# A change to a kernel

A Trainium2 kernel in raw Bass. Each change is traced through the code before it is run; then its result is given, and at the end why.

## The inputs

From the reference program:

~~~python
D_MODEL = 1024
BATCH = 1
SEQ = 512
DEPTH = 2
N_A_LAYERS = DEPTH // 2
N_B_LAYERS = DEPTH - N_A_LAYERS
GLA_HEADS = 4
GLA_DK = D_MODEL // 2 // GLA_HEADS
GLA_DV = D_MODEL // GLA_HEADS
GLA_GATE_RANK = 16
GLA_GATE_NORM = 16.0
GLA_CHUNK = 64
FOX_HEADS = 16
FOX_DH = D_MODEL // FOX_HEADS
FOX_BLOCK = 128
N_EXPERTS = 16
N_GROUPS = 4
EXPERTS_PER_GROUP = N_EXPERTS // N_GROUPS
TOP_K = 2
D_EXPERT = D_MODEL // 2
ALPHA = float((2 * DEPTH) ** 0.25)
BETA = float((8 * DEPTH) ** -0.25)
LN_EPS = 1e-5
RMS_EPS = 1e-6
kernel_name = "yoco_gla_fox_grouped_moe_deepnorm"
_drawn_inputs = setup_inputs
def setup_inputs(seed: int = 0) -> dict:
    key = jax.random.key(seed)
    ks = jax.random.split(key, 24)
    def nrm(k, shape, scale):
        return jax.random.normal(k, shape, jnp.float32) * scale
    HK = GLA_HEADS * GLA_DK
    HV = GLA_HEADS * GLA_DV
    FD = FOX_HEADS * FOX_DH
    s_in = D_MODEL ** -0.5
    x = nrm(ks[0], (BATCH, SEQ, D_MODEL), 1.0)
    gla_w_in = jnp.concatenate([
        nrm(ks[1], (N_A_LAYERS, D_MODEL, 2 * HK), s_in),
        nrm(ks[2], (N_A_LAYERS, D_MODEL, HV), s_in * BETA),
        nrm(ks[3], (N_A_LAYERS, D_MODEL, HV + GLA_GATE_RANK), s_in),
    ], axis=-1)
    gla_w_gk = nrm(ks[4], (N_A_LAYERS, GLA_GATE_RANK, HK), GLA_GATE_RANK ** -0.5)
    gla_b_gk = nrm(ks[5], (N_A_LAYERS, HK), 0.1)
    gla_norm_g = 1.0 + nrm(ks[6], (N_A_LAYERS, GLA_DV), 0.02)
    gla_w_out = nrm(ks[7], (N_A_LAYERS, HV, D_MODEL), (HV ** -0.5) * BETA)
    kv_w = jnp.concatenate([
        nrm(ks[8], (D_MODEL, FD), s_in),
        nrm(ks[9], (D_MODEL, FD), s_in * BETA),
        nrm(ks[10], (D_MODEL, FOX_HEADS), s_in),
    ], axis=-1)
    forget_bias = jax.random.uniform(ks[11], (FOX_HEADS,), jnp.float32, minval=1.0, maxval=4.0)
    fox_w_qg = nrm(ks[12], (N_B_LAYERS, D_MODEL, 2 * FD), s_in)
    fox_w_out = nrm(ks[13], (N_B_LAYERS, FD, D_MODEL), (FD ** -0.5) * BETA)
    router_w = nrm(ks[14], (D_MODEL, N_EXPERTS), s_in)
    router_bias = nrm(ks[15], (N_EXPERTS,), 0.01)
    moe_w_gate = nrm(ks[16], (DEPTH, N_EXPERTS, D_MODEL, D_EXPERT), s_in)
    moe_w_up = nrm(ks[17], (DEPTH, N_EXPERTS, D_MODEL, D_EXPERT), s_in)
    moe_w_down = nrm(ks[18], (DEPTH, N_EXPERTS, D_EXPERT, D_MODEL), (D_EXPERT ** -0.5) * BETA)
    ln_g = 1.0 + nrm(ks[19], (DEPTH, 2, D_MODEL), 0.02)
    ln_b = nrm(ks[20], (DEPTH, 2, D_MODEL), 0.02)
    return {"x": x, "gla_w_in": gla_w_in, "gla_w_gk": gla_w_gk, "gla_b_gk": gla_b_gk,
            "gla_norm_g": gla_norm_g, "gla_w_out": gla_w_out, "kv_w": kv_w,
            "forget_bias": forget_bias, "fox_w_qg": fox_w_qg, "fox_w_out": fox_w_out,
            "router_w": router_w, "router_bias": router_bias, "moe_w_gate": moe_w_gate,
            "moe_w_up": moe_w_up, "moe_w_down": moe_w_down, "ln_g": ln_g, "ln_b": ln_b}
def setup_inputs(seed=0):
    import zlib
    import numpy as np
    out = dict(_drawn_inputs(seed))
    spreads = {}
    factors = {'gla_norm_g': 2.938}
    for name, (base, spread) in spreads.items():
        noise = np.random.default_rng([zlib.crc32(name.encode()), seed]).standard_normal(out[name].shape)
        drawn = base * np.exp(spread * noise) if base else spread * noise
        out[name] = __import__('jax').numpy.asarray(drawn.astype(out[name].dtype))
    for name, factor in factors.items():
        out[name] = (out[name] * factor).astype(out[name].dtype)
    return out
~~~

## The kernel

This version passes the check below. Parts that the changes do not touch are left out, as marked.

~~~python
from contextlib import ExitStack
import concourse.bass as bass
from concourse import mybir
F32 = mybir.dt.float32
F32R = mybir.dt.float32r
BF16 = mybir.dt.bfloat16
I32 = mybir.dt.int32
U32 = mybir.dt.uint32
ALU = mybir.AluOpType
ACT = mybir.ActivationFunctionType
AX = mybir.AxisListType
P = 128
BANK = 512
class Steps:
    def __init__(self, sem):
        self.sem, self.n = sem, 0
    def mark(self, ins):
        self.n += 1
        ins.then_inc(self.sem, 1)
    def settle(self, eng):
        eng.wait_ge(self.sem, self.n)
def yoco_trunk(nc, x, gla_w_in, gla_w_gk, gla_b_gk, gla_norm_g, gla_w_out, kv_w, forget_bias, fox_w_qg,
               fox_w_out, router_w, router_bias, moe_w_gate, moe_w_up, moe_w_down, ln_g, ln_b, out):
    _, S, D = x.shape
    DEPTH, E, _, DE = moe_w_gate.shape
    RANK, HK = gla_w_gk.shape[1:]
    DV = gla_norm_g.shape[1]
    HV = gla_w_out.shape[1]
    H_A = HV // DV
    DK = HK // H_A
    H_B = forget_bias.shape[0]
    DH = fox_w_out.shape[1] // H_B
    CH = 64
    GROUPS = 4
    EPG = E // GROUPS
    T = S // P
    TABLES = 6
# ... lines 38 to 43 stand in the diff
    NEG = -1e37
    LOW = -3e38
    assert DEPTH == 2 and T == 4 and K == 8 and DK == P and S == BANK and DE == BANK and DH == 64
    h_rows = nc.dram_tensor("h_rows", [S, D], F32).ap()
    cum_rows = nc.dram_tensor("cum_rows", [16, S], F32).ap()
    sum_rows = nc.dram_tensor("sum_rows", [S, D], F32).ap()
    RING, PAIRED = 6, 5
    CHUNKS = 4
    GLA_PIECES = 8
    FOX_PIECES = 10
    gla0, fox0 = 0, GLA_PIECES
# ... lines 55 to 60 left out
            seen[2 * p_ % PAIRED] += 1
            landed.append(seen[2 * p_ % PAIRED])
    HALF = K * BANK // 2
# ... lines 64 to 70 stand in the diff
            turns += [("gate", e_), ("up", e_)]
        if e_ >= 1:
            turns.append(("down", e_ - 1))
# ... lines 74 to 79 left out
    def mix_piece(n):
        L, p = (0, n) if n < fox0 else (1, n - fox0)
        return L, p, 2 * p % PAIRED, (2 * p + 1) % PAIRED
    def released_for(n, high):
        L, p, lo_slot, hi_slot = mix_piece(n)
        if p >= (1 if high else 3):
            return before_mix[L] + p - (1 if high else 2)
        return 0
    ctx = ExitStack()
    with ctx:
        def sb(name, shape, dt=F32):
            return ctx.enter_context(nc.sbuf_tensor(name, shape, dt))
        def sem(name):
            return ctx.enter_context(nc.semaphore(name))
# ... lines 94 to 96 left out
        H = sb("resid", [P, T, D])
# ... lines 98 to 111 left out
        gkf = sb("gkf", [P, K, 2, RANK], F32R)
# ... lines 113 to 121 left out
        ln_mv = sb("ln_mv", [P, T, 2])
        ln_bn = sb("ln_bn", [P, T, 2, 6])
        ln_r = sb("ln_r", [P, T, 3])
# ... lines 125 to 134 left out
        ps = ctx.enter_context(nc.psum_tensor("ps", [P, 8, BANK], F32))
        def at(off, *dims):
            n = 1
            for d in dims:
                n *= d
            v = arena[:, off:off + n]
            if len(dims) == 2:
                v = v.rearrange("p (a b) -> p a b", a=dims[0])
            if len(dims) == 3:
                v = v.rearrange("p (a b c) -> p a b c", a=dims[0], b=dims[1])
            return v
        ln_p = at(0, 2, D)
# ... lines 147 to 161 left out
        cumT = at(6144, S)
        kq = at(10240, 3, 2, S)
        o_hi = nc.alloc_sbuf_tensor_at("o_hi", [P, 8, S], F32R, offset=arena_at + 4 * 10240)[:, :, :]
        v_b = at(14336, T, D)
        o_lo = nc.alloc_sbuf_tensor_at("o_lo", [P, T, D], F32R, offset=arena_at + 4 * 14336)[:, :, :]
        rmin = at(18432, 64)
        rsum = at(18496, 64)
        rinv = at(18560, 64)
        f_log, f_tmp = rmin, rinv
        xg = at(2048, 2, D)
        Hp = at(2048, T, D)
        hid, silu = at(4096, BANK), at(4608, BANK)
        hidT, high_arena, xgT = hidT_r[:, :, :], high_r[:, :, :], xgT_r[:, :, :, :]
        yb = at(15744, 2, D)
        y_hi = nc.alloc_sbuf_tensor_at("y_hi", [P, 2, D], F32R, offset=arena_at + 4 * 15744)[:, :, :]
        y_lo = nc.alloc_sbuf_tensor_at("y_lo", [P, 2, D], F32R, offset=arena_at + 4 * 8192)[:, :, :]
# ... lines 178 to 183 stand in the diff
        spare = hT_hi[:, :, :].rearrange("p k s -> p (k s)")
        onehot = spare[:, 0:2 * BANK].rearrange("p (a n) -> p a n", a=2)
        coneh = spare[:, 2 * BANK:3 * BANK]
        info = spare[:, 3 * BANK:3 * BANK + T * E * 4].rearrange("p (t e c) -> p t e c", t=T, c=4)
        rt = [at(14656 + 64 * n, T, E) for n in range(12)]
        rs = [at(14656 + 64 * 12 + 16 * n, T, GROUPS) for n in range(8)]
        rv = [at(14656 + 64 * 14 + 4 * n, T) for n in range(8)]
        total = at(14656 + 64 * 14 + 32, E)[0:1, :]
# ... lines 192 to 196 left out
        w_high, w_low = sem("w_high"), sem("w_low")
# ... lines 198 to 201 left out
        tp_done, tp_act, tp_dve = sem("tp_done"), sem("tp_act"), sem("tp_dve")
        proj_done = sem("proj_done")
        ev_act, ev_dve = sem("ev_act"), sem("ev_dve")
        dve_step, act_step, pool_step = sem("dve_step"), sem("act_step"), sem("pool_step")
# ... lines 206 to 213 left out
        lnp_loaded = sem("lnp_loaded")
        ln_stats, ln_rstd, ln_ready = sem("ln_stats"), sem("ln_rstd"), sem("ln_ready")
        ln_centred, ln_scaled = sem("ln_centred"), sem("ln_scaled")
# ... lines 217 to 227 left out
        silu_done, hid_done, y_ev = sem("silu_done"), sem("hid_done"), sem("y_ev")
        ht_done, ht_high, ht_ev, xt_high = (sem(n) for n in ("ht_done", "ht_high", "ht_ev", "xt_high"))
        c_copy, c_rank, c_hot, c_tbl, c_idx, c_gat, c_xt, c_xe = (
# ... lines 231 to 236 stand in the diff
        fl_done, fl_z, fl_ln, f_ready, cum_done, cum_ev, cum_stored = (
            sem(n) for n in ("fl_done", "fl_z", "fl_ln", "f_ready", "cum_done", "cum_ev", "cum_stored"))
        cum_put = [sem("cum_put0"), sem("cum_put1")]
# ... lines 240 to 265 left out
        U_FOX = len(units)
# ... lines 267 to 317 left out
        TP_X, TP_MIX, TP_RT, TP_L0 = 0, [1], [2, 4], 3
        def turn_bank(turn, t, kk):
            return (2 * t) % 6 + kk if turn == TP_X else kk
        def split_chunk(n, q):
            _, _, lo_slot, hi_slot = mix_piece(n)
            c = slice(q * (K * BANK // CHUNKS), (q + 1) * (K * BANK // CHUNKS))
            return ring[:, lo_slot, c], ring_r[:, hi_slot, c], ring_r[:, lo_slot, c]
# ... lines 325 to 330 left out
        def half_views(L, n):
            slot, c = half_slot(L, n)
            turn = (n % HIGH_HALVES) // 2
            high = high_arena[:, n % 2, :] if turn == 0 else ring_r[:, (4, 5)[turn - 1], c]
            return ring[:, slot, c], high, ring_r[:, slot, c]
        block = ctx.enter_context(nc.Block())
        @block.sync
        def _(sp):
            for t in range(T):
                sp.dma_start(H[:, t, :], x[0, t * P:(t + 1) * P, :]).then_inc(x_loaded[t], 16)
# ... lines 341 to 344 left out
                return w[:, c * BANK:(c + 1) * BANK].rearrange("(k p) n -> p k n", p=P)
            def straight(n0, srcs):
                for m, src in enumerate(srcs):
# ... lines 348 to 354 stand in the diff
                        sp.wait_ge(half_used, half_count(0, held[-1]))
                    if released_for(n, False):
                        sp.wait_ge(w_free, released_for(n, False))
                    load(mix_piece(n)[2], src)
            def load_sums(L):
# ... lines 360 to 362 left out
                for t in range(T):
                    sp.dma_start(H[:, t, :], sum_rows[t * P:(t + 1) * P, :]).then_inc(sums_loaded[t], 16)
            def experts(L):
                for n in range(HALVES):
# ... lines 367 to 377 left out
                    ks = src.shape[1] // 2
                    sp.dma_start(ring[:, slot, c].rearrange("p (k f) -> p k f", k=ks),
                                 src[:, h * ks:(h + 1) * ks, :]).then_inc(half_loaded[n % RAW_HALVES], 16)
# ... lines 381 to 387 left out
            for t in range(T):
                sp.wait_ge(ln_ready, 3 * T + t + 1)
                sp.dma_start(out[0][t * P:(t + 1) * P, :], H[:, t, :]).then_inc(stored, 16)
            sp.wait_ge(stored, 16 * T)
        @block.gpsimd
        def _(pool):
            own = Steps(pool_step)
            last_row = pool.to_reg(S - 1)
            n_const = [0]
            def const(ins):
                n_const[0] += 1
                ins.then_inc(consts, 1)
            def settle():
                pool.wait_ge(consts, n_const[0])
# ... lines 402 to 426 left out
            settle()
            const(pool.affine_select(out=chunk_sums[:, CH:P], in_=chunk_sums[:, CH:P], compare_op=ALU.is_ge,
                                     fill=0.0, base=-CH, pattern=[[0, P - CH]], channel_multiplier=1))
            const(pool.affine_select(out=chunk_sums[:, P:P + CH], in_=chunk_sums[:, P:P + CH],
                                     compare_op=ALU.is_gt, fill=0.0, base=CH, pattern=[[0, CH]],
                                     channel_multiplier=-1))
# ... lines 433 to 442 stand in the diff
                        inverse_deviation(N, s)
                    if s >= 1:
                        pool.wait_ge(ln_ready, N * T + s)
                        pool.dma_start(h_rows[(s - 1) * P:s * P, :], Hp[:, s - 1, :]).then_inc(h_stored, 16)
            def load_ln(N):
                L, which = divmod(N, 2)
                for m, w in enumerate((ln_g, ln_b)):
                    pool.dma_start(ln_p[:, m, :], w[L, which:which + 1, :].to_broadcast([P, D])
                                   ).then_inc(lnp_loaded, 16)
# ... lines 452 to 456 left out
            def scatter(src, rows, done):
                pool.sem_inc(moves, 1)
                pool.indirect_dma_start(out=sum_rows, out_offset=bass.IndirectOffsetOnAxis(ap=rows, axis=0),
                                        in_=src, in_offset=None, bounds_check=last_row, oob_is_err=False,
                                        compute_op=ALU.add).then_inc(done, 16)
            def experts(L):
# ... lines 463 to 509 left out
                    pool.nop()
                with pool.Else():
                    pool.nop()
# ... lines 513 to 528 stand in the diff
            pool.wait_ge(normed, 1)
            load_ln(0)
            layer_norm_rows(0)
            load_ln(1)
            experts(0)
            pool.wait_ge(ln_ready, 2 * T)
# ... lines 535 to 549 left out
        def _(pe):
            def transpose_tile(turn, t, src):
                for kk in range(2):
                    if turn != TP_X:
                        pe.wait_ge(tp_dve, 2 * (4 * turn + t) - 1 + kk)
                    elif t == T - 1:
                        pe.wait_ge(tp_dve, 1 + kk)
                    for j in range(4):
                        mm = pe.transpose(ps[:, turn_bank(turn, t, kk), j * P:(j + 1) * P],
                                          src[:, t, (4 * kk + j) * P:(4 * kk + j + 1) * P], ident[:, :])
                    mm.then_inc(tp_done, 1)
# ... lines 561 to 566 left out
            def unit(u, frees=0, ks=range(K)):
                kind, piece, blk, _ = units[u]
                if ks[0] == 0 and bank_before(u) is not None:
                    pe.wait_ge(*taken(bank_before(u)))
                o = ps[:, bank_of(u), :]
                _, _, lo_slot, hi_slot = mix_piece(piece)
                w_hi, w_lo = (ring_r[:, slot, :].rearrange("p (k n) -> p k n", k=K)
                              for slot in (hi_slot, lo_slot))
                first = u == 0 or all(x_[1] != piece for x_ in units[:u])
                for k in ks:
                    if first and k % (K // CHUNKS) == 0:
                        pe.wait_ge(w_low, CHUNKS * piece + k // (K // CHUNKS) + 1)
                    if kind in ("qa", "ka", "qb", "kb", "gb"):
                        f = slice(blk % 4 * P, (blk % 4 + 1) * P)
                        mm = products(o, (w_hi[:, k, f], w_lo[:, k, f]), hT_block(k, slice(0, S)), k)
                    elif kind == "ob":
                        t = blk[1]
                        if u == U_OUT:
                            pe.wait_ge(o_low, k + 1)
                        left = pair_high(k)[:, t * P:(t + 1) * P], o_lo[:, t, k * P:(k + 1) * P]
                        mm = products(o, left, (w_hi[:, k, :], w_lo[:, k, :]), k)
                    else:
                        t = blk[1]
                        mm = products(o, hT_block(k, slice(t * P, (t + 1) * P)), (w_hi[:, k, :], w_lo[:, k, :]), k)
                if ks[-1] == K - 1:
                    mm.then_inc(proj_done, 1)
                    if frees:
                        if u == U_FOX + T - 1:
                            pe.wait_ge(*taken(U_FOX))
                        marker(frees)
            def marker(frees):
                pe.matmul(ps[:, 7, BANK - 2:BANK], ident[:, :], ident[:, 0:2], start=True, stop=True
                          ).then_inc(w_free, frees)
            def narrow(t, w):
                n = 2 * w.shape[3]
                for k in range(K):
                    for m, part in enumerate(hT_block(k, slice(t * P, (t + 1) * P))):
                        mm = pe.matmul(ps[:, 6, t * n:(t + 1) * n], part,
                                       w[:, k, :, :].rearrange("p a n -> p (a n)"),
                                       start=k == 0 and m == 0, stop=k == K - 1 and m == 1)
                return mm
            def tail(L):
# ... lines 609 to 619 left out
                for s in range(T + 2):
                    if s < T:
                        pe.wait_ge(tp_dve, 2 * (4 * TP_MIX[L] + s + 1))
# ... lines 623 to 625 left out
            def logits(L, s):
                if s >= 2:
                    pe.wait_ge(tp_dve, 2 * (4 * TP_RT[L] + s - 1))
# ... lines 629 to 631 left out
                if 1 <= s <= T:
                    pe.wait_ge(ln_ready, 2 * L * T + s)
# ... lines 634 to 645 left out
            def experts(L):
# ... lines 647 to 664 left out
                def turn_hidden(src):
                    for k in range(KE):
                        mm = pe.transpose(ps[:, 6, k * P:(k + 1) * P], src[:, k * P:(k + 1) * P], ident[:, :])
                    return mm
                def wide(o, left, kind, e):
                    for h in range(2):
                        n = half_of(kind, e, h)
                        pe.wait_ge(half_low, half_count(L, n))
                        _, high, low = (v.rearrange("p (k f) -> p k f", k=K // 2) for v in half_views(L, n))
                        for m in range(K // 2):
                            k = h * (K // 2) + m
# ... lines 676 to 683 stand in the diff
                        for m in range(KE // 2):
                            k = h * (KE // 2) + m
                            rows = slice(k * P, (k + 1) * P)
                            for b in range(2):
                                c = slice(b * BANK, (b + 1) * BANK)
                                mm = products(ps[:, result_bank(e) + b, :], (hidden_of(e)[:, 0, rows], hidden_of(e)[:, 1, rows]),
                                              (high[:, m, c], low[:, m, c]), k, KE)
                        mm.then_inc(half_used, 1)
# ... lines 692 to 700 left out
                for e in range(E + 1):
# ... lines 702 to 705 left out
                        pe.wait_ge(gathered[(e + 1) % 2], 16 * (8 * L + (e + 1) // 2 + 1))
                        turn_rows(xg[:, (e + 1) % 2, :], xt_done)
                    if e < E:
# ... lines 709 to 723 stand in the diff
                    if e + 3 < E:
                        pe.wait_ge(hot, E * L + e + 4)
                        pe.wait_ge(tbl_ev, 2 * (E * L + e + 3))
# ... lines 727 to 729 left out
                with pe.If(most > P):
                    pe.wait_ge(y_ev, 2 * E * (L + 1))
                    pe.wait_ge(y_low, 4 * (L + 1))
                    with pe.Fori(0, E) as e:
                        n_rows = pe.value_load(counts[0:1, bass.ds(e, 1)], min_val=0, max_val=S)
                        with pe.If(n_rows > P):
                            before = pe.value_load(parts[0:1, bass.ds(e, 1)], min_val=0, max_val=6 * E + 1)
                            w_gate, w_up, w_down = (
                                ring[:, slot, :].rearrange("p (k n) -> p k n", k=k)
                                for slot, k in zip(COLD_SLOTS, (K, K, KE)))
                            with pe.Fori(0, 3) as m:
# ... lines 741 to 757 left out
                                turn_hidden(chid).then_inc(c_ht, 1)
# ... lines 759 to 797 left out
            pe.wait_ge(tp_dve, 2 * T)
# ... lines 799 to 875 left out
                    chunk_states(h, t)
                    head_output(h, t - 1)
                head_output(h, T - 1)
# ... lines 879 to 894 stand in the diff
                    pe.wait_ge(f_ready, 1)
                    for t in range(T):
                        for s in range(t + 1):
# ... lines 898 to 955 left out
        def _(act):
            own = Steps(act_step)
# ... lines 958 to 969 left out
            act.dma_start(raw[2], kv_w[:, 2 * D:].rearrange("(k p) n -> p k n", p=P)).then_inc(par_loaded, 16)
            def split_narrow(m):
# ... lines 972 to 977 left out
                act.copy((gkf, rw, gkf)[m][:, :, 0, :], raw[m]).then_inc(par_high, 1)
            def split(n, chunks=range(CHUNKS)):
                L, p, lo_slot, _ = mix_piece(n)
                for q in chunks:
                    if q == 0:
                        act.wait_ge(w_loaded[lo_slot], 16 * landed[n])
                        if released_for(n, True):
                            act.wait_ge(w_free, released_for(n, True))
                    w, high, _ = split_chunk(n, q)
                    act.copy(high, w).then_inc(w_high, 1)
            def take_tile(turn, t):
                for kk in range(2):
                    act.wait_ge(tp_done, 8 * turn + 2 * t + kk + 1)
                    act.copy(hT_hi[:, 4 * kk:4 * kk + 4, t * P:(t + 1) * P],
                             ps[:, turn_bank(turn, t, kk), :].rearrange("p (k n) -> p k n", k=4)).then_inc(tp_act, 1)
            def take(u):
# ... lines 994 to 998 left out
                if kind == "qa":
                    ins = act.copy(q_a[:, blk, :], src)
                elif kind == "va":
                    ins = act.copy(mix[:, blk[1], blk[0] * BANK:(blk[0] + 1) * BANK], src)
                elif kind == "vb":
                    ins = act.copy(v_b[:, blk[1], blk[0] * BANK:(blk[0] + 1) * BANK], src)
                elif kind == "qb":
                    if blk >= 3:
                        act.wait_ge(sc_done, 8 * (blk - 2))
                    ins = act.mul(kq[:, blk % 3, 1, :], src, -float(DH) ** -0.5)
                elif kind == "gb":
                    if blk >= 2:
                        act.wait_ge(o_gated, blk - 1)
                    ins = act.activation(gate_b[:, blk % 2, :], src, ACT.Tanh, scale=0.5)
                ins.then_inc(ev_act, 1)
            def take_normed(L):
                for t in range(T):
                    take_tile(TP_RT[L], t)
                    act.mul(dealt(H[:, t, :], K), blocks(Hp[:, t, :], K), ALPHA).then_inc(h_scaled, 1)
# ... lines 1018 to 1046 left out
            def high_half(L, n):
# ... lines 1048 to 1054 left out
                w, high, _ = half_views(L, n)
                act.copy(high, w).then_inc(half_high, 1)
            def experts(L):
# ... lines 1058 to 1068 left out
                for t in range(T):
                    act.wait_ge(h_scaled, T * L + t + 1)
                    act.dma_start(sum_rows[t * P:(t + 1) * P, :], H[:, t, :]).then_inc(sums_begun, 16)
                take_rows(0)
                def take_hidden(e):
                    act.wait_ge(ht_done, E * L + e + 1)
                    dst = xgT[:, 0, 0, 0:BANK] if e == E - 1 else hidT[:, 0, :]
                    act.copy(dst, ps[:, 6, :]).then_inc(ht_high, 1)
                for e in range(E + 1):
# ... lines 1078 to 1082 left out
                    if e < E:
                        act.wait_ge(half_used, half_count(L, half_of("gate", e, 1)))
                        if e >= 1:
                            act.wait_ge(hid_done, E * L + e)
# ... lines 1087 to 1091 left out
                    if e == E - 1:
                        high_half(L, half_of("down", e, 0))
                        take_hidden(e)
                        high_half(L, half_of("down", e, 1))
                    if e >= 1:
                        act.wait_ge(half_used, half_count(L, half_of("down", e - 1, 1)))
                        if e >= 3:
                            act.wait_ge(scattered[(e - 1) % 2], 16 * (SCATTERED // 2 * L + (e - 1) // 2))
                        dst = y_hi if e > SCATTERED else yb
                        for b in range(2):
                            act.copy(dst[:, (e - 1) % 2, b * BANK:(b + 1) * BANK], ps[:, result_bank(e - 1) + b, :]
# ... lines 1103 to 1108 stand in the diff
                    with act.Fori(0, E) as e:
                        n_rows = act.value_load(counts[0:1, bass.ds(e, 1)], min_val=0, max_val=S)
                        with act.If(n_rows > P):
                            before = act.value_load(parts[0:1, bass.ds(e, 1)], min_val=0, max_val=6 * E + 1)
                            for slot, w in zip(COLD_SLOTS, (moe_w_gate, moe_w_up, moe_w_down)):
# ... lines 1114 to 1129 left out
                            act.nop()
                        act.nop()
                    act.nop()
# ... lines 1133 to 1143 stand in the diff
                act.activation(z_t[:, t, :], ps[:, 6, :], ACT.Abs).then_inc(z_abs, 1)
            take_tile(TP_X, 0)
            take_tile(TP_X, 1)
            split_narrow(0)
            take_tile(TP_X, 2)
            take_tile(TP_X, 3)
            split(gla0)
            split(gla0 + 1)
# ... lines 1152 to 1162 left out
            for t in range(T):
                own.settle(act)
                act.activation(z_t[:, t, :], z_t[:, t, :], ACT.Ln, bias=1.0).then_inc(z_ln, 1)
# ... lines 1166 to 1170 left out
            def exps(h):
                b = h % 2
                for m in range(2):
# ... lines 1174 to 1178 left out
                    for dst, part, sign in ((e_bc, 0, 1.0), (k_inv, 0, -1.0), (k_end, 1, 1.0)):
                        act.activation(dst[:, b, cols].rearrange("p (t n) -> p t n", t=2), src[:, :, part, :],
                                       ACT.Exp, scale=sign).then_inc(bc_exp, 1)
# ... lines 1182 to 1184 left out
            own.settle(act)
            for h in range(H_A):
                if h + 1 < H_A:
                    exps(h + 1)
                for t in range(T):
# ... lines 1190 to 1194 left out
                    act.activation(squares, mix[:, t, h * DV:(h + 1) * DV], ACT.Square,
                                   accum_out=ssq[:, t * H_A + h:t * H_A + h + 1]).then_inc(sq_done, 1)
                split(gla0 + 5, range(h, h + 1))
# ... lines 1198 to 1204 stand in the diff
                    split(fox0 + 1)
            act.wait_ge(fl_z, 1)
            own.mark(act.activation(f_tmp, f_tmp, ACT.Abs))
            own.settle(act)
            own.mark(act.activation(f_tmp, f_tmp, ACT.Exp, scale=-1.0))
            own.settle(act)
            act.activation(f_tmp, f_tmp, ACT.Ln, bias=1.0).then_inc(fl_ln, 1)
            for p in range(2):
                for t in range(T):
                    take(U_FOX + T * p + t)
# ... lines 1215 to 1217 left out
                split(fox0 + 2 + p)
# ... lines 1219 to 1225 left out
            for s in range(STEPS + 3):
# ... lines 1227 to 1243 left out
                if s < STEPS:
                    w = (s % T + 1) * P
                    for a in range(2):
                        g = 2 * s + a
                        act.wait_ge(sc_min, g + 1)
                        act.activation(prob[:, s % 3, a, 0:w], prob[:, s % 3, a, 0:w], ACT.Exp, scale=-1.0,
                                       bias=rmin[:, g:g + 1], accum_out=rsum[:, g:g + 1]).then_inc(p_done, 1)
# ... lines 1251 to 1264 left out
        def _(dve):
            own = Steps(dve_step)
            def do(ins):
                own.mark(ins)
                own.settle(dve)
            def split_narrow(m):
                w = (gkf, rw, gkf)[m]
                dve.wait_ge(par_high, m + 1)
                dve.tensor_tensor(w[:, :, 1, :], narrow_raw[:, m, :].rearrange("p (k n) -> p k n", k=K),
                                  w[:, :, 0, :].bitcast(F32), ALU.subtract).then_inc(par_low, 1)
            def split(n, chunks=range(CHUNKS)):
                for q in chunks:
                    dve.wait_ge(w_high, CHUNKS * n + q + 1)
                    w, high, low = split_chunk(n, q)
                    dve.tensor_tensor(low, w, high.bitcast(F32), ALU.subtract).then_inc(w_low, 1)
            def low_half(L, n):
                dve.wait_ge(half_high, half_count(L, n))
                w, high, low = half_views(L, n)
                dve.tensor_tensor(low, w, high.bitcast(F32), ALU.subtract).then_inc(half_low, 1)
            def take_tile(turn, t):
                for kk in range(2):
                    dve.wait_ge(tp_act, 2 * (4 * turn + t) + kk + 1)
                    block = slice(4 * kk, 4 * kk + 4), slice(t * P, (t + 1) * P)
                    dve.tensor_tensor(hT_lo[:, block[0], block[1]],
                                      ps[:, turn_bank(turn, t, kk), :].rearrange("p (k n) -> p k n", k=4),
                                      hT_hi[:, block[0], block[1]].bitcast(F32), ALU.subtract).then_inc(tp_dve, 1)
            def take(u):
# ... lines 1292 to 1296 left out
                if kind == "ka":
                    ins = dve.tensor_copy(k_a[:, blk, :], src)
                elif kind == "va":
                    ins = dve.tensor_copy(mix[:, blk[1], blk[0] * BANK:(blk[0] + 1) * BANK], src)
                elif kind == "vb":
                    ins = dve.tensor_copy(v_b[:, blk[1], blk[0] * BANK:(blk[0] + 1) * BANK], src)
                elif kind == "kb":
                    if blk >= 3:
                        dve.wait_ge(sc_done, 8 * (blk - 2))
                    ins = dve.tensor_copy(kq[:, blk % 3, 0, :], src)
                ins.then_inc(ev_dve, 1)
            def statistics(N, t):
                for p in range(2):
                    own.mark(dve.bn_stats(ln_bn[:, t, p, :], H[:, t, p * BANK:(p + 1) * BANK]))
                own.settle(dve)
                do(dve.bn_aggr(ln_mv[:, t, :], ln_bn[:, t, :, :].rearrange("p a b -> p (a b)")))
                dve.tensor_scalar(ln_r[:, t, 0:1], ln_mv[:, t, 1:2], LN_EPS, None, ALU.add).then_inc(ln_stats, 1)
            def centre(N, t):
# ... lines 1315 to 1324 stand in the diff
                    dst, src, shift = H[:, t, :], H[:, t, :], ln_p[:, 1, :]
                else:
                    dst, src, shift = (blocks(Hp[:, t, :], K), dealt(H[:, t, :], K),
                                       dealt(ln_p[:, 1, :], K))
                dve.scalar_tensor_tensor(out=dst, in0=src, scalar=ln_r[:, t, 1:2], in1=shift,
                                         op0=ALU.mult, op1=ALU.add).then_inc(ln_ready, 1)
            def tail(L):
                u0, src, gate, _ = tails[L]
                out_piece = units[u0 + 8][1]
                def gate_heads(m):
# ... lines 1335 to 1337 left out
                    dve.tensor_tensor(v, v, gate[:, m % 2, :], ALU.mult).then_inc(gated, 1)
# ... lines 1339 to 1347 left out
                def add(t):
                    for p in range(2):
                        u = u0 + 8 + 2 * t + p
                        dve.wait_ge(proj_done, u + 1)
                        hp = H[:, t, p * BANK:(p + 1) * BANK]
                        dve.scalar_tensor_tensor(out=hp, in0=hp, scalar=ALPHA, in1=ps[:, 2 + u % 4, :],
                                                 op0=ALU.mult, op1=ALU.add).then_inc(ev_dve, 1)
# ... lines 1355 to 1365 left out
            def router(L):
# ... lines 1367 to 1370 left out
                halves = ps[:, 6, 0:2 * T * E].rearrange("p (t a e) -> p t a e", t=T, a=2)
# ... lines 1372 to 1376 left out
                dve.tensor_tensor(rt[0], logits, over_e(rv[0]), ALU.subtract).then_inc(rt_in, 1)
# ... lines 1378 to 1411 left out
                dve.tensor_tensor(picked_b[:, :, :], rt[5], rt[7], ALU.add).then_inc(rt_picked, 1)
# ... lines 1413 to 1424 left out
            def count_parts(L):
# ... lines 1426 to 1444 left out
                dve.tensor_tensor(parts[:, :], scan[:, 0, 8:], part3[:, :], ALU.subtract).then_inc(counted, 1)
                dve.wait_ge(counted, L + 1)
            def experts(L):
# ... lines 1448 to 1450 left out
                def take_table(rows, gate, done):
                    dve.tensor_scalar(rows, ps[:, 7, 0:2], BIG, None, ALU.add).then_inc(done, 1)
                    dve.tensor_reduce(gate, ps[:, 7, 2:4], AX.X, ALU.add).then_inc(done, 1)
                def take_rows(e):
                    for kk in range(2):
                        c = slice(kk * BANK, (kk + 1) * BANK)
                        dve.wait_ge(xt_high, 2 * (E * L + e) + kk + 1)
                        dve.tensor_tensor(xgT[:, e % 2, 1, c], ps[:, kk, :], xgT[:, e % 2, 0, c].bitcast(F32),
                                          ALU.subtract).then_inc(xt_ev, 1)
# ... lines 1460 to 1471 left out
                for e in range(E + 1):
# ... lines 1473 to 1483 left out
                    if e < E:
# ... lines 1485 to 1487 left out
                        dve.wait_ge(ht_done, E * L + e)
                        dve.scalar_tensor_tensor(out=blocks(hid, KE), in0=dealt(silu, KE),
                                                 scalar=tokg[:, e % TABLES:e % TABLES + 1],
                                                 in1=dealt(ps[:, 3, :], KE),
                                                 op0=ALU.mult, op1=ALU.mult).then_inc(hid_done, 1)
# ... lines 1493 to 1499 left out
                    if e < E:
                        dve.wait_ge(ht_high, E * L + e + 1)
                        pair = xgT[:, 0, :, 0:BANK] if e == E - 1 else hidT
                        dve.tensor_tensor(pair[:, 1, :], ps[:, 6, :], pair[:, 0, :].bitcast(F32),
                                          ALU.subtract).then_inc(ht_ev, 1)
                    if e == E - 1:
                        low_half(L, half_of("down", e, 1))
                    if e + 3 < E:
# ... lines 1508 to 1511 left out
                        if e + 3 >= SCATTERED:
                            own.mark(dve.tensor_scalar(tokf[:, a:a + 1], ps[:, 7, 0:1], BIG + 1.0, None, ALU.add))
                            own.mark(dve.tensor_scalar(tile_base, row_id[:, :], row_id[:, 0:1], -1.0,
                                                       ALU.subtract, ALU.mult))
                        take_table(tokv[:, m, :], tokg[:, m:m + 1], tbl_ev)
                        if e + 3 >= SCATTERED:
                            own.settle(dve)
                            own.mark(dve.tensor_scalar(tokc[:, a, :], tile_base, tokf[:, a:a + 1], None, ALU.add))
                    if e == E - 1:
                        own.settle(dve)
                        for a in range(2):
                            for t in range(T):
                                ins = dve.tensor_scalar(onehot[:, a, t * P:(t + 1) * P], slot1[:, :],
                                                        tokc[:, a, t:t + 1], None, ALU.is_equal)
                            ins.then_inc(sum_hot, 1)
                    if e > SCATTERED:
                        for b in range(2):
                            c = slice(b * BANK, (b + 1) * BANK)
# ... lines 1530 to 1535 stand in the diff
                with dve.If(most > P):
                    with dve.Fori(0, E) as e:
                        n_rows = dve.value_load(counts[0:1, bass.ds(e, 1)], min_val=0, max_val=S)
                        with dve.If(n_rows > P):
# ... lines 1540 to 1542 left out
                            with dve.Fori(0, 3) as m:
# ... lines 1544 to 1546 left out
                                dve.tensor_scalar(cold_rank[:, :], cold_rank[:, :], -float(P), None,
                                                  ALU.add).then_inc(c_rank, 1)
# ... lines 1549 to 1560 left out
                                dve.scalar_tensor_tensor(out=blocks(chid, KE), in0=dealt(csilu, KE),
                                                         scalar=cold_gate[:, 0:1], in1=dealt(ps[:, 3, :], KE),
                                                         op0=ALU.mult, op1=ALU.mult).then_inc(c_hid, 1)
# ... lines 1564 to 1575 left out
                N = 2 * L + 1
                def add_sums(t):
                    dve.wait_ge(sums_loaded[t], 16 * (L + 1))
# ... lines 1579 to 1599 stand in the diff
            own.mark(dve.tensor_copy(ones_b[:, :], one[:, :].to_broadcast([P, P])))
            dve.memset(gr_in, 1.0).then_inc(gr_ev, 1)
            z_t = states.rearrange("p a b -> p (a b)").rearrange("p (t n) -> p t n", t=T)
# ... lines 1603 to 1605 left out
            take_tile(TP_X, 0)
            take_tile(TP_X, 1)
            split_narrow(0)
            take_tile(TP_X, 2)
            take_tile(TP_X, 3)
            split(gla0)
# ... lines 1612 to 1625 left out
            for t in range(T):
                dve.wait_ge(z_ln, t + 1)
                dve.tensor_tensor(gk[:, t, :], gk[:, t, :], z_t[:, t, :], ALU.subtract).then_inc(gk_ready, 1)
# ... lines 1629 to 1632 left out
            def decay(h):
                b = h % 2
                dve.wait_ge(bc_exp, 6 * (h + 1))
                dve.scalar_tensor_tensor(out=q_a[:, h, :], in0=q_a[:, h, :], scalar=float(DK) ** -0.5,
                                         in1=e_bc[:, b, :], op0=ALU.mult, op1=ALU.mult).then_inc(decayed, 1)
                for v in (k_inv, k_end):
                    dve.tensor_tensor(v[:, b, :], v[:, b, :], k_a[:, h, :], ALU.mult).then_inc(decayed, 1)
# ... lines 1640 to 1645 left out
            for h in range(H_A):
# ... lines 1647 to 1652 left out
                for n in range(2 * T - 1):
# ... lines 1654 to 1659 left out
                    else:
                        dve.wait_ge(st_done, 7 * h + n)
                        last = n * CH + CH - 1
                        dve.scalar_tensor_tensor(out=states[:, n + 1, :], in0=states[:, n, :],
                                                 scalar=e_bc[:, b, last:last + 1], in1=kv,
                                                 op0=ALU.mult, op1=ALU.add).then_inc(st_done, 1)
# ... lines 1666 to 1669 left out
            dve.tensor_scalar(ssq, ssq, 1.0 / DV, RMS_EPS, ALU.mult, ALU.add).then_inc(rms_in, 1)
# ... lines 1671 to 1682 left out
            dve.wait_ge(fl_done, 1)
            f3 = f_tmp.rearrange("p (t h) -> p t h", t=T)
            halves = ps[:, 6, 0:2 * T * H_B].rearrange("p (t a h) -> p t a h", t=T, a=2)
# ... lines 1686 to 1689 left out
            dve.tensor_tensor(f_log, f_log, f_tmp, ALU.subtract).then_inc(f_ready, 1)
# ... lines 1691 to 1694 left out
            def part_low(p):
                dve.wait_ge(o_high, p + 1)
                dve.tensor_tensor(pair_tokens(o_lo, p), pair_tokens(v_b, p),
                                  pair_high(p).bitcast(F32).rearrange("p (t n) -> p t n", t=T),
                                  ALU.subtract).then_inc(o_low, 1)
# ... lines 1700 to 1748 left out
            for s in range(T + 1):
                for m in ((0, 1, 2), (3, 4), (5, 6), (7,), ())[s]:
# ... lines 1751 to 1753 left out
                    hp = H[:, t, p * BANK:(p + 1) * BANK]
# ... lines 1755 to 1767 left out
def one_hots4(dve, e, dst, done, ranks, slot1):
    T = ranks.shape[1]
    for s in range(T):
        ins = dve.tensor_scalar(dst[:, s * P:(s + 1) * P], slot1[:, :], ranks[:, s, e:e + 1], None, ALU.is_equal)
# ... lines 1772 to 1792 left out
~~~

## The check

Each version is built for the chip and then run in the instruction-level simulator with its race detector on. The run must end, and the outputs must be finite and agree with the reference within bounds. A version can fail by a data race, a semaphore race, a deadlock, NaN or inf, wrong values, a read of memory that it has not written, or a refusal by the build. The simulator fills memory that was never written with NaN and refuses most reads of bytes that still belong to an earlier tile. The race detector takes semaphore waits and drains, with what follows from them, as order. Queue order serves between TensorE's matmuls and transposes, except in the row-tile case below; on another engine it does not order a compute instruction's write after an earlier compute instruction's read, whatever the distance. It also counts as data races, when nothing orders them, two engines on one PSUM bank and 32-partition quadrant, reads included; two matmuls from different row tiles of one tiling mode into one bank and quadrant; and two Pool instructions in which different Q7 cores both read or both write the same 16 partitions, the cores being counted from each operand's start partition. A wait on an engine's compute instruction covers its earlier compute instructions. Most reads of SBUF or PSUM bytes last written under another tensor's name are refused, padding included.

## Change 1, to the kernel above

~~~diff
--- before.py
+++ after.py
@@ -38,6 +38,8 @@
     K = D // P
     KE = DE // P
     CPT = P // CH
+    ROOT_D = 32
+    assert ROOT_D * ROOT_D == D
     ALPHA = float((2 * DEPTH) ** 0.25)
     LN_EPS, RMS_EPS, GATE_NORM = 1e-5, 1e-6, 16.0
     BIG = float(4 * S)
@@ -64,7 +66,7 @@
     HALVES = 6 * E
     RAW_HALVES, HIGH_HALVES = 8, 6
     RAW_SLOTS = [(1, 0, 2, 3), (0, 1, 2, 3)]
-    COLD_SLOTS = (1, 3, 4)
+    COLD_SLOTS = (3, 4, 5)
     turns = []
     for e_ in range(E + 1):
         if e_ < E:
@@ -178,6 +180,7 @@
         tokf, tokc, tile_base = at(18200, 2), at(18208, 2, T), at(18224, T)
         SCATTERED = E - 2
         SUM_BANKS = ((0, 1), (6, 7), (4, 5), (2, 3))
+        deviations = at(2048, D)
         cxg, chid, csilu, chidT = at(2048, D), at(4096, BANK), at(4608, BANK), at(5120, BANK)
         cxgT, cyb = at(6144, D), at(7168, D)
         dummy = at(18000, P)
@@ -231,6 +234,7 @@
             sem("cold_" + n) for n in ("copy", "rank", "hot", "tbl", "idx", "gathered", "xt", "xt_ev"))
         c_gu, c_silu, c_hid, c_ht, c_he, c_y, c_ya, c_yd, c_sca = (
             sem("cold_" + n) for n in ("gate_up", "silu", "hid", "ht", "ht_ev", "y", "y_act", "y_dve", "scattered"))
+        row_mean, row_var = sem("row_mean"), sem("row_var")
         h_scaled, sums_begun = sem("h_scaled"), sem("sums_begun")
         y_low, sum_hot, summed = sem("y_low"), sem("sum_hot"), sem("summed")
         sums_loaded = [sem(f"sums_loaded{n}") for n in range(T)]
@@ -348,7 +352,7 @@
                     n = n0 + m
                     if n == 1:
                         sp.wait_ge(par_loaded, 16 * 7)
-                    if n == fox0:
+                    if n == fox0 + 1:
                         load_sums(0)
                     if n in (fox0, fox0 + 1):
                         held = [m for m in range(HALVES) if half_slot(0, m)[0] == mix_piece(n)[2]]
@@ -433,10 +437,6 @@
             def inverse_deviation(N, t):
                 pool.wait_ge(ln_stats, N * T + t + 1)
                 pool.tensor_tensor(ln_r[:, t, 1:2], ln_r[:, t, 0:1], half[:, 0:1], ALU.pow).then_inc(ln_rstd, 1)
-            def shift(t):
-                pool.wait_ge(lnp_loaded, 64 * DEPTH)
-                pool.wait_ge(ln_scaled, t + 1)
-                pool.tensor_tensor(H[:, t, :], H[:, t, :], ln_p[:, 1, :], ALU.add).then_inc(ln_ready, 1)
             def layer_norm_rows(N):
                 for s in range(T + 1):
                     if s < T:
@@ -513,16 +513,9 @@
                 pool.nop()
                 pool.sem_inc(cold_end, 1)
                 for t in range(T):
-                    if L == 0 and t < 2:
-                        for q in (2 * t, 2 * t + 1):
-                            pool.wait_ge(w_high, CHUNKS * fox0 + q + 1)
-                            w, high, low = split_chunk(fox0, q)
-                            pool.tensor_tensor(low, w, high.bitcast(F32), ALU.subtract).then_inc(w_low, 1)
+                    pool.wait_ge(row_var, T * L + t + 1)
+                    pool.tensor_scalar(ln_r[:, t, 0:1], ln_mv[:, t, 1:2], LN_EPS, None, ALU.add).then_inc(ln_stats, 1)
                     inverse_deviation(2 * L + 1, t)
-                    if L == DEPTH - 1 and t:
-                        shift(t - 1)
-                if L == DEPTH - 1:
-                    shift(T - 1)
             pool.wait_ge(sq_done, T * H_A)
             pool.wait_ge(rms_in, 1)
             pool.tensor_tensor(rms, ssq, half[:, 0:T * H_A], ALU.pow).then_inc(rms_out, 1)
@@ -676,8 +669,8 @@
                             rows = slice(k * P, (k + 1) * P)
                             mm = products(o, (left[:, 0, rows], left[:, 1, rows]), (high[:, m, :], low[:, m, :]), k)
                         mm.then_inc(half_used, 1)
-                def down(e):
-                    for h in range(2):
+                def down(e, halves=(0, 1)):
+                    for h in halves:
                         n = half_of("down", e, h)
                         pe.wait_ge(half_low, half_count(L, n))
                         _, high, low = (v.rearrange("p (k f) -> p k f", k=KE // 2) for v in half_views(L, n))
@@ -709,15 +702,17 @@
                         if e >= 1:
                             pe.wait_ge(hid_done, E * L + e)
                         wide(ps[:, 3, :], xgT[:, e % 2, :, :], "up", e)
-                    if e == E - 1:
-                        pe.wait_ge(ht_ev, E * L + e)
-                        pe.wait_ge(hid_done, E * L + e + 1)
-                        turn_hidden(hid).then_inc(ht_done, 1)
                     if e >= 1:
                         pe.wait_ge(ht_ev, E * L + e)
                         if 2 <= e < E:
                             pe.wait_ge(y_ev, 2 * (E * L + e - 1))
-                        down(e - 1)
+                        if e == E - 1:
+                            down(e - 1, (0,))
+                            pe.wait_ge(hid_done, E * L + e + 1)
+                            turn_hidden(hid).then_inc(ht_done, 1)
+                            down(e - 1, (1,))
+                        else:
+                            down(e - 1)
                     if e < E - 1:
                         pe.wait_ge(hid_done, E * L + e + 1)
                         turn_hidden(hid).then_inc(ht_done, 1)
@@ -879,16 +874,19 @@
             tail(0)
             router(0)
             experts(0)
-            for s in range(T + 1):
-                if s < T:
-                    pe.wait_ge(ln_ready, T + s + 1)
-                    transpose_tile(TP_L0, s, H)
-                if s >= 1:
-                    pe.wait_ge(tp_dve, 2 * (4 * TP_L0 + s))
-                    mm = narrow(s - 1, gkf)
-                    if s == T:
-                        mm.then_inc(fl_done, 1)
-                    unit(U_FOX + s - 1, frees=1 if s == T else 0)
+            for t in range(T):
+                if t == 0:
+                    pe.wait_ge(ln_ready, T + 1)
+                    transpose_tile(TP_L0, 0, H)
+                pe.wait_ge(tp_dve, 2 * (4 * TP_L0 + t + 1))
+                mm = narrow(t, gkf)
+                if t == T - 1:
+                    mm.then_inc(fl_done, 1)
+                unit(U_FOX + t, ks=range(K // 2))
+                if t < T - 1:
+                    pe.wait_ge(ln_ready, T + t + 2)
+                    transpose_tile(TP_L0, t + 1, H)
+                unit(U_FOX + t, frees=1 if t == T - 1 else 0, ks=range(K // 2, K))
             for u in range(U_FOX + T, U_PAIRS):
                 unit(u, frees=1 if u == U_PAIRS - 1 else 0)
                 if u == U_FOX + T:
@@ -1103,6 +1101,8 @@
                                      ).then_inc(y_ev, 1)
                     if e < E - 1:
                         take_hidden(e)
+                    if e == E - 1 and L == 0:
+                        split(fox0)
                 act.wait_ge(counted, L + 1)
                 most = act.value_load(counts[0:1, E:E + 1], min_val=0, max_val=S)
                 with act.If(most > P):
@@ -1133,11 +1133,12 @@
                 with act.Else():
                     act.nop()
                 act.nop()
-                if L == DEPTH - 1:
-                    for t in range(T):
-                        act.wait_ge(ln_centred, t + 1)
-                        act.wait_ge(ln_rstd, (2 * L + 1) * T + t + 1)
-                        act.mul(H[:, t, :], H[:, t, :], ln_r[:, t, 1:2]).then_inc(ln_scaled, 1)
+                for t in range(T):
+                    act.wait_ge(row_mean, T * L + t + 1)
+                    if t:
+                        act.wait_ge(row_var, T * L + t)
+                    act.activation(deviations, H[:, t, :], ACT.Square, scale=1.0 / ROOT_D, bias=ln_bn[:, t, 0, 2:3],
+                                   accum_out=ln_mv[:, t, 1:2]).then_inc(row_var, 1)
             z_t = states.rearrange("p a b -> p (a b)").rearrange("p (t n) -> p t n", t=T)
             def take_logits(t):
                 act.wait_ge(z_min, t + 1)
@@ -1198,7 +1199,6 @@
             tail(0)
             router(0)
             experts(0)
-            split(fox0)
             for t in range(T):
                 take_tile(TP_L0, t)
                 if t == 2:
@@ -1315,10 +1315,7 @@
                 dve.wait_ge(lnp_loaded, 32 * (N + 1))
                 ins = dve.scalar_tensor_tensor(out=H[:, t, :], in0=H[:, t, :], scalar=ln_mv[:, t, 0:1],
                                                in1=ln_p[:, 0, :], op0=ALU.subtract, op1=ALU.mult)
-                if N == 2 * DEPTH - 1:
-                    ins.then_inc(ln_centred, 1)
-                else:
-                    do(ins)
+                do(ins)
             def scale(N, t):
                 dve.wait_ge(ln_rstd, N * T + t + 1)
                 if N % 2:
@@ -1530,6 +1527,8 @@
                             dve.wait_ge(y_ev, 2 * (E * L + e - 1) + b + 1)
                             dve.tensor_tensor(y_lo[:, (e - 1) % 2, c], ps[:, result_bank(e - 1) + b, :],
                                               y_hi[:, (e - 1) % 2, c].bitcast(F32), ALU.subtract).then_inc(y_low, 1)
+                        if L == 0:
+                            split(fox0, range(0, 3) if e == E - 1 else range(3, 4))
                     if e == 3:
                         count_parts(L)
                 most = dve.value_load(counts[0:1, E:E + 1], min_val=0, max_val=S)
@@ -1579,21 +1578,26 @@
                     dve.wait_ge(summed, T * L + t + 1)
                     for p in range(2):
                         hp = H[:, t, p * BANK:(p + 1) * BANK]
-                        own.mark(dve.tensor_tensor(hp, hp, ps[:, SUM_BANKS[t][p], :], ALU.add))
+                        own.mark(dve.tensor_tensor_reduce(out=hp, in0=ps[:, SUM_BANKS[t][p], :], in1=hp, scale=1.0,
+                                                          scalar=0.0, op0=ALU.add, op1=ALU.add,
+                                                          accum_out=ln_bn[:, t, 0, p:p + 1]))
+                    own.settle(dve)
+                    own.mark(dve.tensor_scalar(ln_mv[:, t, 0:1], ln_bn[:, t, 0, 0:1], ln_bn[:, t, 0, 1:2], 1.0 / D,
+                                               ALU.add, ALU.mult))
+                    dve.tensor_scalar(ln_bn[:, t, 0, 2:3], ln_bn[:, t, 0, 0:1], ln_bn[:, t, 0, 1:2],
+                                      -1.0 / (ROOT_D * D), ALU.add, ALU.mult).then_inc(row_mean, 1)
                 add_sums(0)
-                for s in range(T):
+                add_sums(1)
+                for t in range(T):
                     own.settle(dve)
-                    statistics(N, s)
-                    if s >= 1 and L == 0:
-                        take_tile(TP_L0, s - 1)
-                    if s + 1 < T:
-                        add_sums(s + 1)
-                    centre(N, s)
-                    if L == 0:
-                        scale(N, s)
+                    centre(N, t)
+                    if t + 2 < T:
+                        add_sums(t + 2)
+                    if t >= 1 and L == 0:
+                        take_tile(TP_L0, t - 1)
+                    scale(N, t)
                 if L == 0:
                     take_tile(TP_L0, T - 1)
-                    dve.wait_ge(w_low, CHUNKS * (fox0 + 1))
                     split(fox0 + 1)
             dve.wait_ge(consts, 17)
             own.mark(dve.tensor_copy(upto_b[:, :], upto[:, :]))
~~~

### Trace

1. Hunks in order.
- `ROOT_D = 32`: 32*32 = 1024 = D.
- `COLD_SLOTS` (1,3,4) becomes (3,4,5), within the six ring slots.
- `deviations = at(2048, D)`: arena floats 2048..3071, shared with `xg[:, 0]`, `Hp[:, 0]` and `cxg`.
- New semaphores `row_mean`, `row_var`.
- SP: `load_sums(0)` moves from before fox0's load to before fox0+1's.
- Pool: `shift` goes; the fox0 low split goes; a `tensor_scalar` makes variance + eps into `ln_r[:, t, 0:1]`.
- PE: `down` takes halves, and the last hidden transpose moves between the two halves of down(E-2).
- PE: the fox loop splits `unit` into two k ranges around the next transpose.
- ACT: `split(fox0)` moves into experts at e == E-1; the multiply by `ln_r` is replaced by a Square with accumulator on `H[:, t, :]`.
- DVE: `centre` always uses `do`; fox0's low split runs at e = E-1 and E; `add_sums` uses `tensor_tensor_reduce`; the norm loop is reordered and no longer calls `statistics` for odd N.

2. fox0 loaded early: can it overwrite live weights? `mix_piece(fox0)` gives p = 0, so low slot 0 and high slot 1. Halves number 96 in the order gate, up, down. The body of `half_slot` is not printed; with eight raw halves over `(1, 0, 2, 3)`, gate 15 would be halves 88, 89 in slot 1 and up 15 would be 90, 91 in slot 0. SP takes `held` from `half_slot` itself and waits on `held[-1]` before loading slot 0. ACT at e = 15 waits `half_used` for gate 15's second half before it reaches `split(fox0)`, which covers slot 1 on that mapping. `released_for(fox0, True)` is 0, so no further wait applies there. The order holds on the printed lines.

3. Could the early split deadlock? ACT in `split(fox0)` needs SP's load, which needs PE's up 15. The low halves that up 15 needs come before DVE's new `split(fox0, range(0, 3))`. `load_sums(0)`, which depends on the scatters, now stands after fox0's load, so it cannot block it. DVE performs `low_half(L, half_of("down", e, 1))` before waiting on `w_high`, so PE's down 15 has its second low half too. No cycle appears in the printed lines.

4. `w_low` used to be raised by Pool and DVE. It is now raised for fox0 and fox0+1 by DVE alone, in program order, so dropping `dve.wait_ge(w_low, CHUNKS * (fox0 + 1))` costs nothing. Chunks 0..2 and then 3 keep the count that PE expects.

5. Cold slots 3, 4, 5: ACT issues the cold weight loads after waiting, at e = E, on `half_used` for down 15's second half, the last half of the layer. Slot 1 now holds fox0's high part, which the new tuple avoids.

6. PE's fox loop: `unit(U_FOX + t, ks=range(K // 2))` takes the bank wait because `ks[0] == 0`; the second call raises `proj_done`. The transposes between them use banks 0 and 1, while `add` reads unit banks as `2 + u % 4` for tails. `bank_of` is not printed for this unit, so nothing is concluded beyond that.

7. The norm's arithmetic: `ln_bn[:, t, 0, 2:3]` is -(s0+s1)/(32*1024) = -mean/32. With scale 1/32 the Square gives (h-mean)²/1024, and its accumulator sums to the variance. `ln_mv[:, t, 0:1]` is the mean. The reduce has one PSUM input and one SBUF input, which respects the Trainium skill's limit of one PSUM tensor input for a Vector instruction. Bias as a [P,1] operand is also an accepted form on ScalarE. The values are right if the Square sees the uncentred H.

8. `ln_stats` for N = 1 reaches N*T+t+1 = 5..8 through Pool's `tensor_scalar`, after `row_var` T*L+t+1. `ln_rstd` follows, then DVE's `scale`. The output's `ln_ready` target 3*T+t+1 is now met by `scale`, so removing `shift` starves nothing.

9. Does anything hold `centre` behind ACT's read of H? For L = 0, t = 0, DVE in `add_sums(0)` writes `H[:, 0, :]` and raises `row_mean` to 1. ACT's `act.wait_ge(row_mean, T * L + t + 1)` passes, and its Square reads `H[:, 0, :]` and later raises `row_var` to 1.
Meanwhile DVE runs `add_sums(1)`, whose printed waits on other engines are `sums_loaded[1]` and `summed`, raised by SP's DMA and by PE. Then `own.settle(dve)` waits only on `dve_step`, DVE's own semaphore. Then `centre(1, 0)` executes `out=H[:, t, :], in0=H[:, t, :]`.

10. The body of `centre` is complete in the hunk: its one wait before the write is `dve.wait_ge(lnp_loaded, 32 * (N + 1))`, here 64. Pool raises that through `load_ln(0)` and `load_ln(1)`, issued before `experts(0)`. It says nothing about this Square. The `ln_rstd` wait, which does descend from `row_var`, sits in `scale`, after `centre` has already written.

11. Middle trip, t = 1: `scale(1, 0)` waited `ln_rstd` 5, which follows `row_var` 1 only. The Square of tile 1 raises `row_var` to 2, and nothing waits for 2 before `centre(1, 1)` writes `H[:, 1, :]`. Last trip, t = 3: the preceding `scale(1, 2)` proves `row_var` 3, not 4. L = 1 repeats the pattern, with no DVE wait on `row_var`.

12. Did the old code close this? Its `statistics` read H on DVE itself, on the same engine as `centre`, with settled steps after it. Moving the variance to ACT created a cross-engine read that needed an order. The Trainium skill says engines run in parallel and synchronise only through semaphores. The overlap is the full [128, 1024] tile, read by ScalarE and overwritten by VectorE.

13. `deviations` itself: successive ACT writes wait `row_var` T*L+t for t ≥ 1. The mean's reader and the accumulator's reader are ordered through `row_mean` and `row_var`. These do not touch the fault.

14. Weighing: the new operands look legal and no wait cycle is visible. The unordered pair of step 9 exists on every schedule and recurs for each tile; the first is tile 0 in layer 0, ACT's Square reading H against DVE's `centre` writing it. Corrupted variances could also follow, but the detector should report the pair first. The forecast is a data race.

Verdict before the run: it fails with a data race (chance of passing: 4 in 100).

### Result

The version failed with a data race.

~~~text
RaceCondition: Single-core race (core 0)
WRITE(resid) without proper synchronization with prior op READ(resid) which is Activation instruction #361, but this WRITE is only synchronized with Activation instructions through #360.
Prior Instruction I-8698 : ACT Activation wait:S[row_mean]>=1 out=[dt.float32@arena_set+2048:[[18624, 128], [1, 1024]], dt.float32@ln_mv_set+1:[[8, 128], [1, 1]]] in=[dt.float32@resid_set:[[4096, 128], [1, 1024]], dt.float32@ln_bn_set+2:[[48, 128], [1, 1]], 0.03125, 0] func=ActivationFunctionType.Square  update:S[row_var]++1
Current Instruction I-10892 : DVE TensorScalarPtr wait:S[lnp_loaded]>=64 out=[dt.float32@resid_set:[[4096, 128], [1, 1024]]] in=[dt.float32@resid_set:[[4096, 128], [1, 1024]], dt.float32@ln_mv_set:[[8, 128], [1, 1]], dt.float32@arena_set:[[18624, 128], [1, 1024]]] op0=AluOpType.subtract reverse0=False op1=AluOpType.mult reverse1=False apply_transpose=False is_tensor_scalar_addr=False is_scalar_tensor_tensor=True is_tensor_tensor_scan=False negate_second_output=False  update:S[dve_step]++1
~~~

## Trying a fix

Step 9 found this pair and steps 10 and 11 its recurrence. I-8698 is ACT's Square on tile 0 of `resid`, waiting `row_mean` 1 and raising `row_var`. I-10892 is `centre(1, 0)`, waiting only `lnp_loaded` 64. DVE needs a `row_var` wait of its own before each `centre`, in both layers.

~~~diff
--- before.py
+++ after.py
@@ -1591,4 +1591,5 @@
                 for t in range(T):
                     own.settle(dve)
+                    dve.wait_ge(row_var, T * L + t + 1)
                     centre(N, t)
                     if t + 2 < T:
~~~

The count T * L + t + 1 is reached exactly when the Square of tile t completes, so each write of H follows its ACT read in both layers. No cycle arises: that Square needs `row_mean` of tile t, which `add_sums(t)` raises before `centre(N, t)`, and `add_sums(3)` precedes the first `take_tile`. The risks left are the left-out slot mapping, the early fox0 split, the new cold slots and the reduce's accumulator semantics, any of which the first race could have hidden. Chance of passing: 83 in 100.

The patched version passed the check.

The run confirms the cure in the simulator; the patched version was not run on a chip. It gives up DVE centring a tile during that tile's Square. The other hunks passed together, none tested alone. Of steps 10 and 11, only step 11 gives the recurrence; step 10 rules out the `lnp_loaded` wait. "before each `centre`" overstates the need: in layer 0 tiles 2 and 3 were already ordered through `take_tile(TP_L0, 0)`. "each write of H follows its ACT read" is false of `add_sums`, which writes first.

## Why change 1 failed

The rule is from the Trainium skill's overview page, "Trainium Architecture — The Big Picture": engines are ordered only by semaphores, and unsynced concurrent access to the same memory is a real hazard. Before the change `statistics` read H on DVE itself, and its `own.settle(dve)` stood between that read and the in-place write. On the chip a late Square would sum data that `centre` had already rewritten, in part or in whole, into the variance; how often it would be late was not measured.

The trace in hindsight. Step 9 decided it, and step 10 closes the escape through `lnp_loaded`. Step 11's counts hold: `ln_rstd` 5 follows `row_var` 1, and `scale(1, 2)` proves `row_var` 3. Steps 2, 3 and 6 rested partly on left-out bodies (`half_slot`, the start of the expert loops, `bank_of`). The patched version keeps those hunks and passed, so no fault of theirs showed in the check. Step 14 is false for layer 0 where it says that the pair recurs for each tile, and step 11 misses an order for its last trip. In layer 0 DVE runs `take_tile(TP_L0, 0)` at t = 1, after `centre(1, 1)`, and it waits on `tp_act` from an ACT copy that follows all four Squares. So only tiles 0 and 1 are exposed in layer 0, while layer 1, which makes no such call, leaves all four exposed.

To carry over. When a statistic moves from the engine that rewrites a buffer in place to another engine, check that a wait descending from the new reader's completion stands before the first in-place write that follows that read in the program, and not only before a later use of the statistic.
